# A change to a kernel

A Trainium2 kernel in Tile. Each change is traced through the code before it is run; then its result is given, and at the end why.

## The reference

~~~python
import numpy as np
def setup_inputs():
    batch, heads, seq, dim = 8, 12, 512, 64
    return {
        "Q": np.random.randn(batch, heads, seq, dim).astype(np.float32),
        "K": np.random.randn(batch, heads, seq, dim).astype(np.float32),
        "V": np.random.randn(batch, heads, seq, dim).astype(np.float32),
    }
def reference(Q: np.ndarray, K: np.ndarray, V: np.ndarray) -> np.ndarray:
    Q_feat = np.maximum(0, Q)
    K_feat = np.maximum(0, K)
    KV = np.einsum('bhkd,bhkv->bhdv', K_feat, V)
    K_sum = np.sum(K_feat, axis=2)
    numerator = np.einsum('bhqd,bhdv->bhqv', Q_feat, KV)
    denominator = np.einsum('bhqd,bhd->bhq', Q_feat, K_sum)
    return (numerator / (denominator[:, :, :, None] + 1e-10)).astype(np.float32)
import numpy as _np_drawn
_drawn = setup_inputs
def setup_inputs():
    _np_drawn.random.seed(103631162)
    return _drawn()
~~~

## The kernel

This version passes the check below.

~~~python
from concourse import mybir
import concourse.bass as bass
import concourse.tile as tile
def kernel_body(
    tc: tile.TileContext,
    Q: bass.AP,
    K: bass.AP,
    V: bass.AP,
    out: bass.AP,
):
    nc = tc.nc
    tc.close()
    tc.compile()
    B, H, S, D = Q.shape
    assert D == 64
    P = 128
    D1, D4 = D + 1, D + 4
    R = S * 4 // P
    RQ = 2 * R
    U = RQ // 2
    NO = B * H // 8
    assert NO * 8 == B * H and R == 16
    RING = 6
    NOUT = 9
    FETCH = 128
    RUNS = (1,) * 11
    HEAD = 4
    fp32 = mybir.dt.float32
    bf16 = mybir.dt.bfloat16
    Act = mybir.ActivationFunctionType
    Alu = mybir.AluOpType
    PE, PL, VE, AC, SP = nc.tensor, nc.gpsimd, nc.vector, nc.scalar, nc.sync
    def view(X):
        return X.rearrange("b h s d -> (b h s d)").rearrange("(n p f) -> n p f", p=P, f=RQ * D)
    Qr, Kr, Vr, Or = view(Q), view(K), view(V), view(out)
    def sb(name, shape, dt):
        return nc.alloc_sbuf_tensor(name, shape, dt)[:]
    handles = []
    def sems(*names):
        new = [nc.alloc_semaphore(n) for n in names]
        handles.extend(new)
        return new
    ident = sb("ident", [P, P], bf16)
    ident32 = sb("ident32", [P, P], fp32)
    mask_k = sb("mask_k", [P, 2], fp32)
    mask_v = sb("mask_v", [P, 2], fp32)
    mask_h = sb("mask_h", [P, 8, 2], fp32)
    k_all = sb("k_all", [P, RING, RQ, D], bf16)
    v_all = sb("v_all", [P, RING, RQ, D], bf16)
    q_all = sb("q_all", [P, RING + 1, U * P], bf16)
    o_sb = [sb(f"o_sb{i}", [P, RQ, D], fp32) for i in range(NOUT)]
    k8, v8 = o_sb[0], o_sb[1]
    q_sb = sb("q_sb", [P, U, P], bf16)
    qt_sb = sb("qt_sb", [P, U, P], bf16)
    kf = [sb(f"kf{i}", [P, R, 2, D], bf16) for i in range(2)]
    vo = [sb(f"vo{i}", [P, R, 2, D4], bf16) for i in range(2)]
    kvd = sb("kvd", [P, 8, 2 * D1], bf16)
    ot = sb("ot", [P, U, 8, 16], fp32)
    own = sb("own", [P, U, 8, 2], fp32)
    den = sb("den", [P, RQ], fp32)
    rec = [sb(f"rec{i}", [P, RQ], fp32) for i in range(2)]
    ps_kv = nc.alloc_psum_tensor("ps_kv", [P, 2, 512], fp32)[:]
    ps_q = [nc.alloc_psum_tensor(f"ps_q{i}", [P, 512], fp32)[:] for i in range(2)]
    ps_o = [nc.alloc_psum_tensor(f"ps_o{i}", [P, 1024], fp32)[:] for i in range(2)]
    ps_den = ps_q[1][:, 0:256].rearrange("p (u h c) -> p u h c", u=U, h=8)
    ID, STG, PR0, PR1, DEN, NRM0, NRM1, DV = sems(
        "id", "stg", "pr0", "pr1", "den", "nrm0", "nrm1", "dv")
    VC, KVD, OT = sems("vc", "kvd", "ot")
    CQ0, CQ1, CK0, CK1, CB0, CB1, CD, CO0, CO1 = sems(
        "cq0", "cq1", "ck0", "ck1", "cb0", "cb1", "cd", "co0", "co1")
    landed = {}
    ALL, LAST, FIN = sems("all", "last", "fin")
    stored = [sems(f"st{o}")[0] if o + NOUT < NO else ALL if o < NO - 2 else LAST for o in range(NO)]
    def land(name):
        landed[name], = sems(name)
        return landed[name]
    def at_line(eng):
        eng.addr_align(FETCH, offset=0, max_nops=0)
    def hold(eng):
        eng.wait_ge(ALL, 16 * (NOUT - 2))
        eng.wait_ge(LAST, 32)
        eng.sem_inc(FIN, 1)
    SP.dma_start(out=k8.rearrange("p r d -> p (r d)"), in_=Kr[0]).then_inc(land("k0"), 16)
    AC.dma_start(out=v8.rearrange("p r d -> p (r d)"), in_=Vr[0]).then_inc(land("v0"), 16)
    for eng in (PL, AC, VE):
        at_line(eng)
    PL.dma_start(out=q_all[:, RING], in_=Qr[0], single_packet=True).then_inc(land("q0"), 16)
    run_of = {0: 0}
    def slot(o):
        return (o - 1) % RING if o > 0 else RING
    def load(o, n):
        last, to = o + n - 1 - RING, slot(o)
        for X, tile_, c, freed in ((Kr, k_all, "k", [PR1]), (Vr, v_all, "v", [VC, PR1]), (Qr, q_all, "q", [STG])):
            if last > 0:
                for s in freed:
                    PL.wait_ge(s, last + 1)
            t = tile_ if c == "q" else tile_.rearrange("p n r d -> p n (r d)")
            PL.dma_start(out=t[:, to:to + n], in_=X[o:o + n].rearrange("n p f -> p n f"),
                         single_packet=True).then_inc(land(f"{c}{o}"), 16)
        for i in range(o, o + n):
            run_of[i] = o
    def store(eng, o):
        eng.wait_ge(NRM1, o + 2)
        kw = {"single_packet": True} if eng is PL else {}
        eng.dma_start(out=Or[o], in_=o_sb[(o + 2) % NOUT].rearrange("p r d -> p (r d)"), **kw).then_inc(stored[o], 16)
    PL.memset(ident, 0.0).then_inc(ID, 1)
    PL.wait_ge(ID, 1)
    PL.affine_select(out=ident, in_=ident, compare_op=Alu.not_equal, fill=1.0, base=0,
                     pattern=[[-1, P]], channel_multiplier=1).then_inc(ID, 1)
    o, done = 1, 0
    for n in RUNS:
        while done < o + n - 1 - RING - HEAD + 1:
            store(PL, done)
            done += 1
        load(o, n)
        o += n
    assert o == NO
    for i in range(done, NO - 2):
        store(PL, i)
    hold(PL)
    for i in range(NO - 2, NO):
        store(SP, i)
    seen = set()
    def arrived(eng, c, o):
        s = landed[f"{c}{run_of[o]}"]
        if (eng.engine, s.num) not in seen:
            seen.add((eng.engine, s.num))
            eng.wait_ge(s, 16)
    def back(j):
        for v in range(8):
            t = PE.transpose(ps_o[j][:, P * v:P * v + P], ot[:, 8 * j + v].rearrange("p h c -> p (h c)"), ident32)
        t.then_inc((CB0, CB1)[j], 1)
    def turn(i):
        PE.wait_ge(STG, i)
        for j in range(2):
            if j:
                PE.wait_ge(DEN, i)
            dst = ps_q[j].bitcast(bf16).rearrange("p (u f) -> p u f", u=U // 2)
            for u in range(U // 2):
                t = PE.transpose(dst[:, u], q_sb[:, j * (U // 2) + u], ident)
            t.then_inc((CQ0, CQ1)[j], 1)
        for g in range(2):
            if g == 0:
                PE.wait_ge(VC, i)
            PE.wait_ge((PR0, PR1)[g], i)
            for r in range(R):
                for half in range(2):
                    rows = slice(64 * half, 64 * half + 64)
                    t = PE.matmul(ps_kv[:, half, 0:2 * (D + 2)].rearrange("p (t d) -> p t d", t=2),
                                  kf[g][rows, r].rearrange("p s d -> p (s d)"), vo[g][rows, r, :, 1:D4 - 1],
                                  start=(g == 0 and r == 0), stop=(g == 1 and r == R - 1), skip_group_check=True)
            t.then_inc((CK0, CK1)[g], 1)
        PE.wait_ge(OT, i)
        back(0)
        back(1)
        PE.wait_ge(KVD, i)
        for u in range(U):
            t = PE.matmul(ps_den[:, u], qt_sb[:, u], kvd[:, :, 0:2 * D1:2 * D1 - 1],
                          start=True, stop=True, skip_group_check=True)
        t.then_inc(CD, 1)
        q = qt_sb.rearrange("p u (h c) -> p u h c", h=8)
        for j in range(2):
            PE.wait_ge((NRM0, NRM1)[j], i)
            ps = ps_o[j].rearrange("p (h u c) -> p h u c", h=4, u=U)
            for h in range(4):
                t = PE.matmul(ps[:, h], kvd[:, 4 * j + h, 1:2 * D + 1], q[:, :, 4 * j + h, :],
                              start=True, stop=True, skip_group_check=True)
            t.then_inc((CO0, CO1)[j], 1)
    with nc.Fori(1, NO + 1, engines=bass.OrderedEngineSet([PE.engine]), head_slot={PE.engine: 0}) as i:
        turn(i)
    PE.wait_ge(OT, NO + 1)
    back(0)
    back(1)
    hold(PE)
    def v_rows(o, g):
        rows = slice(R * g, R * g + R)
        return v_all[:, slot(o), rows] if o > 0 else v8[:, rows]
    def k_rows(o, g):
        rows = slice(R * g, R * g + R)
        return k_all[:, slot(o), rows] if o > 0 else k8[:, rows]
    def v_scalar(o):
        arrived(AC, "v", o)
        if o == 0:
            AC.wait_ge(ID, 4)
        AC.activation(vo[0][:, :, 1, 2:D + 2], v_rows(o, 0), Act.Copy, scale=mask_v[:, 1:2]).then_inc(VC, 1)
    v_scalar(0)
    for o in range(NO):
        for j in range(2):
            AC.wait_ge((CQ0, CQ1)[j], o + 1)
            AC.activation(qt_sb[:, j * (U // 2):(j + 1) * (U // 2)],
                          ps_q[j].bitcast(bf16).rearrange("p (u f) -> p u f", u=U // 2), Act.Relu)
        AC.wait_ge(CK1, o + 1)
        for s in range(2):
            for c in range(2):
                t = AC.copy(
                    kvd[64 * c:64 * c + 64, s::2, c * D1:c * D1 + D1].rearrange("p (g t) d -> p g t d", t=2),
                    ps_kv[64 * s:64 * s + 64, :, 0:2 * (D + 2)].rearrange(
                        "p g (t d) -> p g t d", t=2)[:, :, :, c:c + D1])
        t.then_inc(KVD, 1)
        if o + 1 < NO:
            v_scalar(o + 1)
        for j in range(2):
            AC.wait_ge((CO0, CO1)[j], o + 1)
            t = AC.copy(ot[:, :, 4 * j:4 * j + 4],
                        ps_o[j].rearrange("p (h u c) -> p u h c", h=4, u=U))
        t.then_inc(OT, 1)
    hold(AC)
    def prep(o, g):
        arrived(VE, "k", o)
        for s in range(2):
            VE.tensor_scalar(kf[g][:, :, s, :], k_rows(o, g), scalar1=0.0,
                             scalar2=mask_k[:, s:s + 1], op0=Alu.max, op1=Alu.mult)
        arrived(VE, "v", o)
        for t in range(1 + g):
            x = VE.tensor_scalar(vo[g][:, :, t, 2:D + 2], v_rows(o, g), scalar1=mask_v[:, t:t + 1],
                                 scalar2=None, op0=Alu.mult)
        x.then_inc((PR0, PR1)[g], 1)
    def stage(o):
        arrived(VE, "q", o)
        VE.tensor_copy(q_sb.rearrange("p u f -> p (u f)"), q_all[:, slot(o)]).then_inc(STG, 1)
    def norm(o):
        dst = o_sb[(o + 2) % NOUT]
        if o >= NOUT:
            VE.wait_ge(stored[o - NOUT], 16)
        VE.wait_ge(DV, 2 * o + 2 + DV0)
        if o == NOUT - 1:
            VE.wait_ge(VC, 1)
        for j in range(2):
            rs = slice(R * j, R * j + R)
            VE.wait_ge((CB0, CB1)[j], o + 2)
            VE.tensor_tensor(dst[:, rs], ps_o[j].rearrange("p (r d) -> p r d", d=D),
                             rec[o % 2][:, rs].unsqueeze(2).to_broadcast([P, R, D]),
                             op=Alu.mult).then_inc((NRM0, NRM1)[j], 1)
    def denominators(o):
        VE.wait_ge(CD, o + 1)
        VE.scalar_tensor_tensor(
            own.rearrange("p u h c -> p u (h c)"), ps_den.rearrange("p u h c -> p u (h c)"), 1e-10,
            mask_h.rearrange("p h c -> p (h c)").unsqueeze(1).to_broadcast([P, U, 16]),
            op0=Alu.add, op1=Alu.mult).then_inc(DEN, 1)
        VE.wait_ge(DEN, o + 2)
        VE.tensor_reduce(out=den.rearrange("p (u c) -> p u c", c=2), in_=own.rearrange("p u h c -> p u c h"),
                         op=Alu.add, axis=mybir.AxisListType.X).then_inc(DV, 1)
        VE.wait_ge(DV, 2 * o + 1 + DV0)
        VE.reciprocal(rec[o % 2], den).then_inc(DV, 1)
    for t in range(2):
        VE.memset(mask_v[:, t:t + 1], 0.0)
    VE.memset(kvd.rearrange("p h d -> p (h d)").bitcast(fp32), 0.0)
    VE.memset(ot.rearrange("p u h c -> p (u h c)"), 0.0).then_inc(OT, 1)
    ones = [vo[g][:, :, :, 1:D4 - 1][:, :, :, 0:D + 2:D1] for g in range(2)]
    VE.memset(ones[0], 0.0)
    VE.memset(ones[1], 0.0).then_inc(DV, 1)
    VE.wait_ge(DV, 1)
    for t in range(2):
        for half in range(2):
            b = 64 * half + 32 * t
            VE.memset(mask_v[b:b + 32, t:t + 1], 1.0)
            for g in range(2):
                VE.memset(ones[g][b:b + 32, :, t], 1.0)
    VE.wait_ge(ID, 2)
    VE.tensor_copy(ident32, ident).then_inc(ID, 1)
    VE.wait_ge(ID, 3)
    for c in range(2):
        VE.tensor_reduce(out=mask_h[:, :, c], in_=ident32.rearrange("p (h b) -> p h b", h=8),
                         op=Alu.add, axis=mybir.AxisListType.X)
    VE.tensor_reduce(out=mask_k, in_=ident32.rearrange("p (t s b) -> p s t b", t=4, s=2),
                     op=Alu.add, axis=mybir.AxisListType.XY).then_inc(ID, 1)
    DV0 = 1
    VE.wait_ge(ID, 4)
    for s in (DEN, NRM0, NRM1):
        VE.sem_inc(s, 1)
    prep(0, 0)
    prep(0, 1)
    stage(0)
    for o in range(NO):
        if o + 1 < NO:
            VE.wait_ge(CK0, o + 1)
            prep(o + 1, 0)
            stage(o + 1)
        if o > 0:
            norm(o - 1)
        denominators(o)
        if o + 1 < NO:
            prep(o + 1, 1)
    norm(NO - 1)
    hold(VE)
    SP.wait_ge(FIN, 4)
    used = sorted(s.num for s in handles)
    assert used == list(range(used[0], used[-1] + 1))
    SP.sem_clear(range(used[0], used[-1] + 1))
_INS = ['Q', 'K', 'V']
_OUTS = [((8, 12, 512, 64), 'float32')]
def kernel(**inputs):
    import numpy as _np
    import concourse.bacc as _bacc
    import concourse.tile as _tile
    from concourse import mybir as _mybir
    from concourse.bass_utils import run_bass_kernel_spmd as _run
    nc = _bacc.Bacc("TRN2", target_bir_lowering=False, num_devices=1)
    arrays, args = {}, []
    for name in _INS:
        a = _np.ascontiguousarray(inputs[name])
        if a.dtype.kind in "iu":
            a = a.astype(_np.int64)
        arrays[f"in_{name}_dram"] = a
        args.append(nc.dram_tensor(f"in_{name}_dram", a.shape, _mybir.dt.from_np(a.dtype), kind="ExternalInput").ap())
    for i, (shape, dtype) in enumerate(_OUTS):
        dt = _mybir.dt.from_np(_np.dtype(dtype))
        args.append(nc.dram_tensor(f"out_{i}_dram", shape, dt, kind="ExternalOutput").ap())
    with _tile.TileContext(nc) as tc:
        kernel_body(tc, *args)
    r = _run(nc, [arrays], core_ids=[0])
    got = tuple(r.results[0][f"out_{i}_dram"] for i in range(len(_OUTS)))
    return got[0]
~~~

## The check

Each version is built for the chip and then run in the instruction-level simulator with its race detector on. The run must end, and the outputs must be finite and agree with the reference within bounds. A version can fail by a data race, a semaphore race, a deadlock, NaN or inf, wrong values, a read of memory that it has not written, or a refusal by the build. The simulator fills memory that was never written with NaN and refuses most reads of bytes that still belong to an earlier tile. Tile gives a tile its slot at its first write; tiles of one tag take their slots in the order in which the code first writes them, while other ready work may be reordered; a deadlock over slots is found when the kernel is built.

## Change 1, to the kernel above

~~~diff
--- before.py
+++ after.py
@@ -9,6 +9,7 @@
     out: bass.AP,
 ):
     nc = tc.nc
+    nc.tensor.addr_align(256, offset=0, max_nops=0)
     tc.close()
     tc.compile()
     B, H, S, D = Q.shape
@@ -22,9 +23,8 @@
     assert NO * 8 == B * H and R == 16
     RING = 6
     NOUT = 9
-    FETCH = 128
-    RUNS = (1,) * 11
-    HEAD = 4
+    RUNS = (1, 1, 2, 2, 2, 1, 1, 1)
+    HEAD = 5
     fp32 = mybir.dt.float32
     bf16 = mybir.dt.bfloat16
     Act = mybir.ActivationFunctionType
@@ -53,7 +53,8 @@
     q_sb = sb("q_sb", [P, U, P], bf16)
     qt_sb = sb("qt_sb", [P, U, P], bf16)
     kf = [sb(f"kf{i}", [P, R, 2, D], bf16) for i in range(2)]
-    vo = [sb(f"vo{i}", [P, R, 2, D4], bf16) for i in range(2)]
+    vo_all = sb("vo", [P, 2, R, 2, D4], bf16)
+    vo = [vo_all[:, i] for i in range(2)]
     kvd = sb("kvd", [P, 8, 2 * D1], bf16)
     ot = sb("ot", [P, U, 8, 16], fp32)
     own = sb("own", [P, U, 8, 2], fp32)
@@ -74,16 +75,12 @@
     def land(name):
         landed[name], = sems(name)
         return landed[name]
-    def at_line(eng):
-        eng.addr_align(FETCH, offset=0, max_nops=0)
     def hold(eng):
         eng.wait_ge(ALL, 16 * (NOUT - 2))
         eng.wait_ge(LAST, 32)
         eng.sem_inc(FIN, 1)
     SP.dma_start(out=k8.rearrange("p r d -> p (r d)"), in_=Kr[0]).then_inc(land("k0"), 16)
     AC.dma_start(out=v8.rearrange("p r d -> p (r d)"), in_=Vr[0]).then_inc(land("v0"), 16)
-    for eng in (PL, AC, VE):
-        at_line(eng)
     PL.dma_start(out=q_all[:, RING], in_=Qr[0], single_packet=True).then_inc(land("q0"), 16)
     run_of = {0: 0}
     def slot(o):
@@ -166,11 +163,8 @@
                 t = PE.matmul(ps[:, h], kvd[:, 4 * j + h, 1:2 * D + 1], q[:, :, 4 * j + h, :],
                               start=True, stop=True, skip_group_check=True)
             t.then_inc((CO0, CO1)[j], 1)
-    with nc.Fori(1, NO + 1, engines=bass.OrderedEngineSet([PE.engine]), head_slot={PE.engine: 0}) as i:
+    with PE.Fori(1, NO + 2) as i:
         turn(i)
-    PE.wait_ge(OT, NO + 1)
-    back(0)
-    back(1)
     hold(PE)
     def v_rows(o, g):
         rows = slice(R * g, R * g + R)
@@ -181,7 +175,7 @@
     def v_scalar(o):
         arrived(AC, "v", o)
         if o == 0:
-            AC.wait_ge(ID, 4)
+            AC.wait_ge(ID, 5)
         AC.activation(vo[0][:, :, 1, 2:D + 2], v_rows(o, 0), Act.Copy, scale=mask_v[:, 1:2]).then_inc(VC, 1)
     v_scalar(0)
     for o in range(NO):
@@ -204,6 +198,10 @@
             t = AC.copy(ot[:, :, 4 * j:4 * j + 4],
                         ps_o[j].rearrange("p (h u c) -> p u h c", h=4, u=U))
         t.then_inc(OT, 1)
+    AC.wait_ge(KVD, NO)
+    AC.wait_ge(VC, NO)
+    AC.sem_inc(KVD, 1)
+    AC.sem_inc(VC, 1)
     hold(AC)
     def prep(o, g):
         arrived(VE, "k", o)
@@ -242,30 +240,22 @@
                          op=Alu.add, axis=mybir.AxisListType.X).then_inc(DV, 1)
         VE.wait_ge(DV, 2 * o + 1 + DV0)
         VE.reciprocal(rec[o % 2], den).then_inc(DV, 1)
-    for t in range(2):
-        VE.memset(mask_v[:, t:t + 1], 0.0)
     VE.memset(kvd.rearrange("p h d -> p (h d)").bitcast(fp32), 0.0)
     VE.memset(ot.rearrange("p u h c -> p (u h c)"), 0.0).then_inc(OT, 1)
-    ones = [vo[g][:, :, :, 1:D4 - 1][:, :, :, 0:D + 2:D1] for g in range(2)]
-    VE.memset(ones[0], 0.0)
-    VE.memset(ones[1], 0.0).then_inc(DV, 1)
-    VE.wait_ge(DV, 1)
-    for t in range(2):
-        for half in range(2):
-            b = 64 * half + 32 * t
-            VE.memset(mask_v[b:b + 32, t:t + 1], 1.0)
-            for g in range(2):
-                VE.memset(ones[g][b:b + 32, :, t], 1.0)
     VE.wait_ge(ID, 2)
     VE.tensor_copy(ident32, ident).then_inc(ID, 1)
     VE.wait_ge(ID, 3)
-    for c in range(2):
-        VE.tensor_reduce(out=mask_h[:, :, c], in_=ident32.rearrange("p (h b) -> p h b", h=8),
-                         op=Alu.add, axis=mybir.AxisListType.X)
+    VE.tensor_reduce(out=mask_v, in_=ident32.rearrange("p (a t b) -> p t a b", a=2, t=2),
+                     op=Alu.add, axis=mybir.AxisListType.XY).then_inc(ID, 1)
     VE.tensor_reduce(out=mask_k, in_=ident32.rearrange("p (t s b) -> p s t b", t=4, s=2),
-                     op=Alu.add, axis=mybir.AxisListType.XY).then_inc(ID, 1)
-    DV0 = 1
+                     op=Alu.add, axis=mybir.AxisListType.XY)
+    VE.tensor_reduce(out=mask_h, in_=ident32.rearrange("p (h b) -> p h b", h=8).unsqueeze(2).to_broadcast([P, 8, 2, 16]),
+                     op=Alu.add, axis=mybir.AxisListType.X)
     VE.wait_ge(ID, 4)
+    VE.tensor_copy(vo_all.rearrange("p g r t d -> p (g r) t d")[:, :, :, 1:D4 - 1][:, :, :, 0:D + 2:D1],
+                   mask_v.unsqueeze(1).unsqueeze(3).to_broadcast([P, 2 * R, 2, 2])).then_inc(ID, 1)
+    DV0 = 0
+    VE.wait_ge(ID, 5)
     for s in (DEN, NRM0, NRM1):
         VE.sem_inc(s, 1)
     prep(0, 0)
@@ -281,6 +271,9 @@
         denominators(o)
         if o + 1 < NO:
             prep(o + 1, 1)
+    for s in (STG, PR0, PR1):
+        VE.wait_ge(s, NO)
+        VE.sem_inc(s, 1)
     norm(NO - 1)
     hold(VE)
     SP.wait_ge(FIN, 4)
~~~

### Trace

1. Hunks in order.
 - An `addr_align(256, ...)` on PE ahead of `tc.close()`.
 - `FETCH` goes, `RUNS` becomes (1,1,2,2,2,1,1,1), and `HEAD` becomes 5.
 - `vo` becomes two slices of `vo_all`.
 - `at_line` and its three calls go.
 - The PE loop becomes `PE.Fori(1, NO + 2)`, and the tail `wait OT / back(0) / back(1)` goes.
 - AC waits for ID 5 instead of 4.
 - AC ends with waits and `sem_inc` on KVD and VC.
 - The mask set-up is rewritten over `ident32`, `mask_v`, `mask_h`, `vo_all` and ID, with `DV0 = 0`.
 - VE adds waits and `sem_inc` on STG, PR0 and PR1 before `norm(NO - 1)`.

2. Loads. B·H = 96, so NO = 12. RUNS sums to 11, so `assert o == NO` holds. The runs start at 1, 2, 3, 5, 7, 9, 10, 11. Their slots are 0; 1; 2,3; 4,5; 0,1; 2; 3; 4, and no pair wraps past RING = 6. For o = 5, n = 2, `last` is 0 and slots 4,5 are fresh. For o = 7, n = 2, `last` is 2, so PL waits for PR1, VC and STG at 3. Those values cover octets 1 and 2, the two being replaced. For o = 11, `last` is 5 and the waits are for 6. `run_of` maps octet 8 to landing semaphore 7, so `arrived` waits on the pair's DMA.

3. Stores with HEAD = 5. The loop bound is o + n − 11, which is 0 at o = 10 and 1 at o = 11, so store 0 precedes load 11. Can this lock? Store 0 waits for NRM1 at 2, which `norm(0)` gives during VE's trip 1. That trip needs only octets 1 and 2, already loaded. `norm(9)` waits for `stored[0]`, 10 for 1 and 11 for 2, and all are issued by PL without needing those norms. ALL still collects stores 3 to 9, giving 112 = 16·7. No cycle.

4. Masks. `mask_v` sums `ident32` viewed as (a=2, t=2, b=32) over a and b. Row p gets 1 at t = (p // 32) % 2, the rows the removed memsets marked. `mask_h` reduces [P,8,2,16], broadcast along c, into [P,8,2], the same values as the two removed reduces. Inputs are fp32 with a single one per row, so sums are exact. Both are VE operations on SBUF.

5. The ones columns. `vo_all` rearranged is [P,32,2,68]; the slice 1:67 with step 65 gives columns 1 and 66, shape [P,32,2,2]. The source `mask_v.unsqueeze(1).unsqueeze(3)` is indexed by t, matching the removed `ones[g][b:b + 32, :, t]`. It covers zeros and ones for both g. The matmul reads columns 1 to 66. Columns 2 to 65 come from `prep` and `v_scalar`, so no byte is read unwritten. The (g r) merge is contiguous.

6. ID order. PL gives 1 and 2, VE's copy gives 3, the `mask_v` reduce 4, and the ones copy 5. The copy waits for ID 4 before it reads `mask_v`; the Trainium skill's VectorE page says the DRAIN does not make a same-engine read-after-write safe. `mask_k` and `mask_h` are issued before the copy on a strict FIFO engine, and VE waits for ID 5 before `prep`. AC also waits for 5. The `kvd` and `ot` memsets precede all of this.

7. DV. The old memset increment is gone along with its wait, and DV0 = 0 matches. `denominators(0)` waits for 1 after the reduce, and the reciprocal gives 2. `norm(0)` waits for 2, and `norm(11)` waits for 24 = 12·2. OT still starts at 1 from its memset.

8. PE trips 1 to 12 keep their waits. Trip 13 replaces the tail. What does it require?
 - STG 13: twelve stages plus VE's `sem_inc`.
 - DEN 13: one plus twelve denominators.
 - VC 13: twelve `v_scalar` plus AC's `sem_inc`.
 - PR0 and PR1 13: twelve each plus `sem_inc`.
 - OT 13: one plus twelve.
 
 VE posts its three before `norm(11)`, so nothing there depends on trip 13. `back(0)` and `back(1)` then bring CB0 and CB1 to 13, which `norm(11)` awaits. KVD 13 comes from AC after its last OT. NRM0 and NRM1 reach 13 after `norm(11)`. The order resolves.

9. Does trip 13 overwrite something live? `ps_q[0]` was last read by AC's Relu for o = 11, before KVD 12, which PE awaited in trip 12. `ps_q[1]` holds `ps_den`, read by VE before DEN 13. `ps_kv` was last copied before KVD 12. `ps_o` is rewritten by `back` after OT 13 and by the last matmuls after the NRM waits. The operands `q_sb`, `kf`, `vo`, `qt_sb` and `kvd` have no later writer. No bank is read by another engine meanwhile.

10. The added `sem_inc`s. Each follows a wait on the same semaphore at 12 by the same engine (`VE.wait_ge(s, NO)`, `AC.wait_ge(KVD, NO)`, `AC.wait_ge(VC, NO)`). The thirteenth count therefore cannot stand in for the twelfth, and no wait can be met by two increments.

11. The closing clear. Trip 13 raises CQ0, CQ1, CK0, CK1, CD, CO0 and CO1 to 13, and nobody waits for those values. CQ and CK come from PE operations ahead of `back(1)`, whose CB1 is awaited, and the TensorE page says MATMULs complete in program order. CD and CO0/CO1 come after `back`. `hold(PE)` then waits for ALL and LAST and increments FIN, and SP clears after FIN 4. The PSUM page warns that a sequencer increment is no completion signal, so formally the last CO1 increment and the clear are linked by no wait. In time, LAST needs store 11 to finish, with a fixed cost near 2 µs after NRM1 13. The four CO1 matmuls start at that same NRM1 value and take well under that. The counts land before the clear. Whether the detector flags an increment that nobody awaits against a final clear is not shown by the printed lines.

12. Builder calls. `addr_align` with `max_nops=0` was already used on other engines, here on PE and before `tc.close()`. `PE.Fori` is a single-engine loop whose body still uses `i` in waits. The printed lines do not show either one's checks. No reference to `FETCH` or `at_line` remains.

13. Weighing. Counts, masks, ring slots and the extra trip all agree. The riskiest new access is trip 13's rewriting of `ps_q[1]` and `ps_o`, closed by `PE.wait_ge(DEN, i)` and `PE.wait_ge((NRM0, NRM1)[j], i)`. The residual doubt is step 11, a possible semaphore race at the clear, followed by the builder calls. The forecast is a pass.

Verdict before the run: it passes the check (chance of passing: 66 in 100).

### Result

The version failed with a semaphore race.

~~~text
SemaphoreRace: SP (I-777) clears semaphore 117:cd from 13 to 0 but is not ordered after these increments of it, which may then land after it:
  PE (I-282) (incremented it to 13)
~~~

## Trying a fix

Step 11 found this fault: SP's I-777 clears 117:cd, and PE's I-282, the `CD` increment of trip 13, has no awaited successor. `CO0` and `CO1` share the slip. Waiting for the last, `CO1` at `NO + 1`, covers all three by PE's completion order.

~~~diff
--- before.py
+++ after.py
@@ -278,4 +278,5 @@
     hold(VE)
     SP.wait_ge(FIN, 4)
+    SP.wait_ge(CO1, NO + 1)
     used = sorted(s.num for s in handles)
     assert used == list(range(used[0], used[-1] + 1))
~~~

`CO1` reaches 13 only when the last matmul of trip 13 completes, after those that raise `CD` and `CO0`, so SP clears afterwards. The unmodified kernel already left `CK0` at 12 unawaited, covered by `CK1`, which supports this order. Trip 13 never waits for SP after its stores, so no deadlock arises. The remaining risk is that the detector wants a direct wait on each semaphore, or another fault behind this one. Chance of passing: 89 in 100.

The patched version passed the check.

The pass confirms that the clear now follows the last count of trip 13, and that neither a deadlock nor a further fault lay behind it; the patched version was not run on a chip. This is a cure, with one wait added: `CO1` is PE's last matmul increment. The change stays whole, and the wait comes after SP's stores are issued. The same wait before `hold(AC)` is another place, untested.

## Why change 1 failed

The deciding rule is in the message: a clear must be ordered after every earlier increment of the semaphore that it clears. `FIN` does not give that order, since `eng.sem_inc(FIN, 1)` in `hold(PE)` is a sequencer increment and does not signal that earlier matmuls have completed.

Before the change, the loop ended with trip 12, whose CD and CO counts were awaited, and the tail raised only CB0 and CB1, which `norm(11)` awaited.

Harm on a chip is unclear: the final store probably gives ample time, but nothing guarantees it.

The trace in hindsight. Step 11 reached the fault and closed it wrongly. It found that "formally the last CO1 increment and the clear are linked by no wait", and then wrote "The counts land before the clear", resting on an estimate of store time against matmul time. A duration is not an ordering, and the check lists a semaphore race among its failures. That nobody needs the value 13 does not excuse an increment, since the clear covers the whole range.

Step 13 then ranked the matter as a residual doubt and forecast a pass. Of the deciding steps, 2, 3, 8 and 10 hold when recounted, and the patched version passed with the loads, stores, trip 13 and added increments that they describe. Step 12's doubt about the builder calls is settled as well, since both versions were built and run.

To carry over. When a loop gains a trip whose increments have no consumer, follow each one to the final `sem_clear` and require a wait that covers it. A later sequencer increment with no covering wait or drain before it, or an estimate of time, does not order it.
